# A change to a kernel

A Trainium2 kernel in raw Bass. Each change is traced through the code before it is run; then its result is given, and at the end why.

## The inputs

From the reference program:

~~~python
D_MODEL = 2048
BATCH = 1
SEQ = 256
DEPTH = 2
MIX_WIDTH = D_MODEL
HEAD_DIM = 128
ATTN_WIDTH = MIX_WIDTH // 2
N_HEADS = ATTN_WIDTH // HEAD_DIM
POOL_WIDTH = MIX_WIDTH - ATTN_WIDTH
POOL_WINDOWS = (2, 4, 8, 16)
N_POOL_GROUPS = len(POOL_WINDOWS)
POOL_GROUP = POOL_WIDTH // N_POOL_GROUPS
IN_WIDTH = 3 * ATTN_WIDTH + POOL_WIDTH
DILATED_CONFIGS = ((128, 1), (512, 4), (2048, 16))
Q_BLOCK = 64
ROPE_DIM = HEAD_DIM // 4
ROPE_THETA = 500000.0
D_FF = 4 * D_MODEL
EPS = 1e-6
NEG_BIG = -1e30
kernel_name = "hybrid_dilated_attn_multiscale_pool_encoder"
_drawn_inputs = setup_inputs
def setup_inputs(seed: int = 0) -> dict:
    key = jax.random.key(seed)
    ks = jax.random.split(key, 16)
    f32 = jnp.float32
    def gain(k, n):
        return 1.0 + 0.05 * jax.random.normal(k, (DEPTH, n), f32)
    x = jax.random.normal(ks[0], (BATCH, SEQ, D_MODEL), f32)
    positions = jnp.broadcast_to(jnp.arange(SEQ, dtype=jnp.int32), (BATCH, SEQ))
    return {
        "x": x,
        "positions": positions,
        "g_mix_pre": gain(ks[1], D_MODEL),
        "w_in": jax.random.normal(ks[2], (DEPTH, D_MODEL, IN_WIDTH), f32) * D_MODEL ** -0.5,
        "g_attn_out": gain(ks[3], ATTN_WIDTH),
        "w_pool": jax.random.normal(ks[4], (DEPTH, N_POOL_GROUPS, POOL_GROUP, POOL_GROUP), f32) * POOL_GROUP ** -0.5,
        "pool_scale": 1.0 + 0.1 * jax.random.normal(ks[5], (DEPTH, POOL_WIDTH), f32),
        "g_pool_out": gain(ks[6], POOL_WIDTH),
        "w_out": jax.random.normal(ks[7], (DEPTH, MIX_WIDTH, D_MODEL), f32) * MIX_WIDTH ** -0.5,
        "g_mix_post": gain(ks[8], D_MODEL),
        "g_ffn_pre": gain(ks[9], D_MODEL),
        "w_up": jax.random.normal(ks[10], (DEPTH, D_MODEL, D_FF), f32) * D_MODEL ** -0.5,
        "w_down": jax.random.normal(ks[11], (DEPTH, D_FF, D_MODEL), f32) * D_FF ** -0.5,
        "g_ffn_post": gain(ks[12], D_MODEL),
    }
def setup_inputs(seed=0):
    import zlib
    import numpy as np
    out = dict(_drawn_inputs(seed))
    spreads = {}
    factors = {}
    for name, (base, spread) in spreads.items():
        noise = np.random.default_rng([zlib.crc32(name.encode()), seed]).standard_normal(out[name].shape)
        drawn = base * np.exp(spread * noise) if base else spread * noise
        out[name] = __import__('jax').numpy.asarray(drawn.astype(out[name].dtype))
    for name, factor in factors.items():
        out[name] = (out[name] * factor).astype(out[name].dtype)
    return out
~~~

## The kernel

This version passes the check below. Parts that the changes do not touch are left out, as marked.

~~~python
import numpy as np
import concourse.bass as bass
from concourse import mybir
F32 = mybir.dt.float32
F32R = mybir.dt.float32r
I32 = mybir.dt.int32
ALU = mybir.AluOpType
ACT = mybir.ActivationFunctionType
AX = mybir.AxisListType
P = 128
D = 2048
SEQ = 256
DEPTH = 2
T = SEQ // P
HALF_W = D // 2
HEADS = HALF_W // 128
# ... lines 17 to 23 left out
CH = 512
# ... lines 25 to 28 left out
CHUNKS = D // CH
# ... lines 30 to 59 left out
POST_SLOT = {(1, 0, 3): 0, (1, 1, 2): 1, (1, 1, 3): 0, (0, 0, 3): 0, (0, 1, 3): 1}
LAST_LAYER = 2
EDGE = max(WINDOWS) // 2
RING = 2 * PAIRS
RAW = PAIRS
XG_SLOTS = 2
T_INIT = POST_LAYER // 2
def trunc_bits(v, bits):
    m, e = np.frexp(v)
    return float(np.ldexp(np.trunc(np.ldexp(m, bits)), int(e) - bits))
def build(nc, x_in, positions, g_mix_pre, w_in, g_attn_out, w_pool, pool_scale, g_pool_out,
          w_out, g_mix_post, g_ffn_pre, w_up, w_down, g_ffn_post, out):
    top = [((nc.sbuf_base + 31) // 32) * 32]
    def region(nbytes):
        at = top[0]
        top[0] += (nbytes + 31) // 32 * 32
        assert top[0] <= nc.sbuf_usable_end, top[0]
        return at
    def at(name, shape, dtype, offset):
        return nc.alloc_sbuf_tensor_at(name, shape, dtype, offset=offset)
    def own(name, shape, dtype=F32):
        return at(name, shape, dtype, region(4 * int(np.prod(shape[1:]))))
    x = own("x", [P, T, D])
    raw = own("raw", [P, RAW, 2 * CH])
    w_hi = own("w_hi", [P, RING, 2 * CH], F32R)
    w_lo = own("w_lo", [P, RING, 2 * CH], F32R)
# ... lines 86 to 96 stand in the diff
    wp_hi = at("wp_hi", [P, len(WINDOWS) * 2, GROUP], F32R, r_f)
    wp_lo = at("wp_lo", [P, len(WINDOWS) * 2, GROUP], F32R, r_f + 4 * (KT + 8) * SEQ)
    r_u = r_f + 4 * 8 * SEQ
    wide_row = SEQ + 2 * EDGE
    u_sum = [at(f"u_sum{n}", [P, 2, wide_row], F32, r_u + 8 * wide_row * n) for n in range(2)]
    rstd_row = at("rstd_row", [P, SEQ], F32, r_u + 16 * wide_row)
    u_t = at("u_t", [P, 8, wide_row], F32, r_u + 16 * wide_row + 4 * SEQ)
    y_sq = at("y_sq", [P, 2, 2 * SEQ], F32, r_f + 4 * KT * SEQ)
    y_sum = at("y_sum", [P, 2 * SEQ], F32, r_f + 4 * KT * SEQ + 16 * SEQ)
    r_acc = region(4 * T * D)
    acc = at("acc", [P, T, D], F32, r_acc)
    pooled_all = at("pooled_all", [P, 2 * len(WINDOWS), SEQ], F32, r_acc)
    pooled_hi = at("pooled_hi", [P, 2 * len(WINDOWS), SEQ], F32R, r_acc)
    tmp_i = at("tmp_i", [P, T, SEQ], I32, r_acc + 4 * D)
    tmp = [at(f"tmp{n}", [P, T, SEQ], F32, r_acc + 4 * D + 2048 * (n + 1)) for n in range(3)]
    r_qkv = region(4 * 6 * T * CH)
    assert r_qkv == r_acc + 4 * T * D
    proj = at("proj", [P, UNITS_A, T, CH], F32, r_acc + 4 * D)
    r_pooled = r_acc + 4 * D + 4 * 6 * T * CH
    pooled = at("pooled", [P, 2 * len(WINDOWS), SEQ], F32, r_pooled)
    pooled_lo = at("pooled_lo", [P, 2 * len(WINDOWS), SEQ], F32R, r_pooled)
    junk = at("junk", [P, CH], F32, r_qkv + 4 * T * CH)
    h_f = at("h_f", [P, T, 4, P], F32, r_qkv + 8 * T * CH)
    act_f = at("act_f", [P, T, CH], F32, r_qkv)
    r_post = region(4 * D)
    post_row = at("post_row", [P, D], F32, r_post)
    w_pool_s = at("w_pool_s", [P, len(WINDOWS) * 2, GROUP], F32, r_post)
    r_xg = region(4 * XG_SLOTS * CH)
    xg = at("xg", [P, XG_SLOTS, CH], F32, r_xg)
    rope_tmp = at("rope_tmp", [P, 4, 4, 4, ROPE // 2], F32, r_xg)
    ident = own("ident", [P, P])
    bias = own("bias", [P, T, SEQ])
    over_count = own("over_count", [P, len(WINDOWS), SEQ])
    rows_mix = at("rows_mix", [2 * KT, P], F32, r_f)
    rows_others = at("rows_others", [5 * KT, P], F32, r_f + 4 * P)
# ... lines 132 to 141 left out
    neg_max = own("neg_max", [P, HEADS, T])
    den = own("den", [P, HEADS, T])
    rden = own("rden", [P, HEADS, T])
# ... lines 145 to 152 left out
    acc_pair = [nc.alloc_psum_tensor(f"acc_pair{t}", [P, 2, CH], F32) for t in range(T)]
    acc_bank = [pair[:, 0, :] for pair in acc_pair]
    s_bank = [pair[:, 1, :] for pair in acc_pair]
    t_bank = [nc.alloc_psum_tensor(f"t_bank{n}", [P, CH], F32) for n in range(2)]
    o_bank = nc.alloc_psum_tensor("o_bank", [P, CH], F32)
    ssa_bank = nc.alloc_psum_tensor("ssa_bank", [P, CH], F32)
    sem = nc.alloc_semaphore
    gains_loaded, others_loaded, pos_loaded = (sem("gains_loaded"), sem("others_loaded"),
                                               sem("pos_loaded"))
    ones_made, warm_done = sem("ones_made"), sem("warm_done")
    x_loaded = [sem(f"x_loaded{n}") for n in range(2 * CHUNKS)]
    raw_loaded = [sem(f"raw_loaded{p}") for p in range(RAW)]
    raw_used, h_f_ready = sem("raw_used"), sem("h_f_ready")
    pool_w_loaded = sem("pool_w_loaded")
    post_row_loaded = sem("post_row_loaded")
    stored = sem("stored")
    hi_made, lo_made, w_used = sem("hi_made"), sem("lo_made"), sem("w_used")
    acc_done = sem("acc_done")
    acc_free = [sem(f"acc_free{t}") for t in range(T)]
    tb_done = [sem(f"tb_done{n}") for n in range(2)]
    tb_free = [sem(f"tb_free{n}") for n in range(2)]
    x_ready, xg_ready = sem("x_ready"), sem("xg_ready")
    st_hi, st_lo = sem("st_hi"), sem("st_lo")
    h_hi_made, h_lo_made = sem("h_hi_made"), sem("h_lo_made")
    sq_done, mean_ready, rstd_ready = sem("sq_done"), sem("mean_ready"), sem("rstd_ready")
    x_squared = sem("x_squared")
    post_ready, last_ready = sem("post_ready"), sem("last_ready")
    last_squared = sem("last_squared")
    f_ready, fhi_made, flo_made = sem("f_ready"), sem("fhi_made"), sem("flo_made")
    setup_done, gains_turned, gains_ready, gain_ready = (sem("setup_done"), sem("gains_turned"),
                                                         sem("gains_ready"), sem("gain_ready"))
    ident_made, table_step, count_ready, bias_ready = (sem("ident_made"), sem("table_step"),
                                                      sem("count_ready"), sem("bias_ready"))
    angle_ready, rope_table_ready = sem("angle_ready"), sem("rope_table_ready")
    row_done, row_ready = sem("row_done"), sem("row_ready")
    pooled_made, pooled_hi_made = sem("pooled_made"), sem("pooled_hi_made")
    wp_hi_made = sem("wp_hi_made")
    u_step, pooled_ready, y_done = sem("u_step"), sem("pooled_ready"), sem("y_done")
# ... lines 191 to 196 stand in the diff
    o_folded, ssa_done = sem("o_folded"), sem("ssa_done")
    def h_cols(t):
        return slice(t * P, (t + 1) * P)
    def c_cols(c):
        return slice(c * CH, (c + 1) * CH)
    def halves(row):
        return row.rearrange("p (a n) -> p a n", a=2)
    def in_turn(row):
        return row.rearrange("p (a n) -> p n a", a=2)
    def put_back(row):
        return row.rearrange("p (n a) -> p a n", a=2)
    ld = bass.ds
    def f_out(dst, u, t):
        return dst[:, ld(u * 4, 4), h_cols(t)]
    def f_part(dst, u, b):
        return dst[:, ld(u * 4 + 2 * b, 2), :]
    def h_pair(l, h, i):
        return 2 * (l * 16 + h * 8 + i)
    def result_stands(eng, t, result, hu):
        if t == 0:
            eng.wait_ge(acc_done, result + 1)
        else:
            eng.wait_ge(w_used, RING + PAIRS * hu + PAIRS)
    with nc.Block() as block:
        @block.sync
        def _(sp):
# ... lines 223 to 306 left out
        def _(pe):
            def pair(t, p, hu, half, hi, lo, k0, bank, first, last, result):
# ... lines 309 to 314 left out
                for k in range(2):
                    kt = k0 + 2 * p + k
                    xh, xl = hi[:, kt, h_cols(t)], lo[:, kt, h_cols(t)]
                    wh = in_turn(w_hi[:, slot, c_cols(k)])
                    wl = in_turn(w_lo[:, slot, c_cols(k)])
                    pe.matmul(bank[:, :], xh, wh, start=begin and k == 0, stop=False)
                    pe.matmul(bank[:, :], xh, wl, start=False, stop=False)
                    mm = pe.matmul(bank[:, :], xl, wh, start=False, stop=end and k == 1)
                if t == 1:
                    mm.then_inc(w_used, 1)
                elif end:
                    mm.then_inc(acc_done, 1)
# ... lines 327 to 334 left out
            def turned_unit(hu, result, before=None):
                for n in range(4):
# ... lines 337 to 339 left out
                    for p in range(PAIRS):
# ... lines 341 to 351 left out
                        for m, k, col in places:
                            x_hi = h_both[:, 2 * slot + k, 0, :]
                            mm = pe.matmul(acc_pair[b][:, m, 0:SEQ], w_lo[:, slot, col:col + P],
                                           x_hi.rearrange("p (a n) -> p n a", a=2),
                                           start=False, stop=(slot, k) == (7, 1))
                        if b == 1:
                            mm.then_inc(w_used, 1)
                    if (b, half) == (0, 1):
                        mm.then_inc(acc_done, 1)
            def h_turns(l, h, which):
                for i in which:
# ... lines 363 to 366 left out
                    for j in range(4):
                        tr = pe.transpose(t_bank[i % 2][:, h_cols(j)],
                                          x[:, t, c * CH + j * P:c * CH + (j + 1) * P],
                                          ident[:, :])
# ... lines 371 to 382 left out
            def idle_turns(n):
                for j in range(n):
                    pe.transpose(o_bank[:, h_cols(j % 4)], ident[:, :], ident[:, :])
# ... lines 386 to 388 left out
            pe.transpose(s_bank[0][:, 0:2 * KT], rows_mix[:, :], ident[0:2 * KT, 0:2 * KT]
                         ).then_inc(gains_turned, 1)
            def x_turn(t, c):
# ... lines 392 to 396 left out
                for j in range(4):
                    tr = pe.transpose(t_bank[t][:, h_cols(j)],
                                      x[:, t, c * CH + j * P:c * CH + (j + 1) * P], ident[:, :])
                tr.then_inc(tb_done[t], 1)
            def others_turn():
                pe.wait_ge(others_loaded, 16 * 4)
                pe.transpose(ssa_bank[:, 0:5 * KT], rows_others[:, :], ident[0:5 * KT, 0:5 * KT]
                             ).then_inc(gains_turned, 1)
            def first_slot(t, k):
                mm = pe.matmul(acc_bank[t][:, :], h_f[:, t, k, :], in_turn(raw[:, 0, c_cols(k)]),
                               start=k == 0, stop=False)
                if (t, k) == (1, 1):
                    mm.then_inc(raw_used, 1)
# ... lines 410 to 438 left out
            for l in range(DEPTH):
# ... lines 440 to 444 left out
                def spread_rstd(n, p):
                    if (n, p) == (0, 2):
                        pe.wait_ge(rstd_ready, T + l * RS_LAYER + RS_X1 + T)
                        for t in range(T):
                            mm = pe.matmul(o_bank[:, h_cols(t)],
                                           rstd[:, COL_X1 + t:COL_X1 + t + 1].to_broadcast([P, P]),
                                           ident[:, :], start=True, stop=True)
                        mm.then_inc(row_done, 1)
# ... lines 453 to 456 left out
                def pool_out(g):
# ... lines 458 to 460 left out
                    for m in range(2):
                        for ct in range(2):
                            out_m = s_bank[g % 2][:, m * SEQ:(m + 1) * SEQ]
                            wh, wl = (part[:, 2 * g + ct, m * P:(m + 1) * P] for part in (wp_hi, wp_lo))
                            ph, pl = (in_turn(part[:, 2 * g + ct, :]) for part in (pooled_hi, pooled_lo))
                            pe.matmul(out_m, wh, ph, start=ct == 0, stop=False)
                            pe.matmul(out_m, wl, ph, start=False, stop=False)
                            mm = pe.matmul(out_m, wh, pl, start=False, stop=ct == 1)
                    mm.then_inc(y_done, 1)
                def sum_y():
                    pe.wait_ge(y_folded, l + 1)
                    for t in range(T):
                        mm = pe.matmul(ssa_bank[:, T + t:T + t + 1], y_sum[:, h_cols(t)],
                                       ones[:, :], start=True, stop=True)
                    mm.then_inc(ssy_done, 1)
                def turn_qk(c):
                    if c == 0:
                        pe.wait_ge(rope_step, l * 12 + 12)
                    for e in range(2):
                        h = 2 * c + e
                        if c > 0:
                            pe.wait_ge(tb_free[e], l * 8 + 2 * c)
                        for n, first_unit in enumerate((2, 4)):
                            for t in range(T):
                                tr = pe.transpose(
                                    t_bank[e][:, n * SEQ + t * P:n * SEQ + (t + 1) * P],
                                    proj[:, first_unit + h // 4, t, h_cols(h % 4)], ident[:, :])
                        tr.then_inc(tb_done[e], 1)
                def scores(c):
                    for e in range(2):
                        pe.wait_ge(tb_free[e], l * 8 + 2 * c + 1)
                        if c == 0:
                            pe.wait_ge(y_lo_made, l * 4 + 3 + e)
# ... lines 494 to 502 stand in the diff
                        pe.wait_ge(prob_ready, l * HEADS + 2 * c + e + 1)
                        pe.wait_ge(tb_free[e], l * 8 + 2 * c + 1)
                        for kt in range(T):
# ... lines 506 to 512 stand in the diff
                        for t in range(T):
                            pe.wait_ge(acc_free[t], a0 + 8 + 1)
                    else:
                        pe.wait_ge(xg_ready, l * XG_LAYER + XG_O + c)
                        pe.wait_ge(o_squared, l * 4 + c)
                    for e in range(2):
                        h = 2 * c + e
                        pe.wait_ge(tb_free[e], l * 8 + 2 * c + 2)
                        for kt in range(T):
                            mm = pe.matmul(o_bank[:, e * SEQ:(e + 1) * SEQ],
                                           proj[:, 6 + h // 4, kt, h_cols(h % 4)],
                                           probs_t[:, e, kt, :], start=kt == 0, stop=kt == 1)
                    mm.then_inc(o_done, 1)
                def with_v0(n, p):
                    if (n, p) == (0, 2):
                        pool_out(0)
                        pool_out(1)
                    if (n, p) == (2, 2):
                        pool_out(2)
                        pool_out(3)
                def with_v1(n, p):
                    if (n, p) == (1, 2):
                        sum_y()
                    if (n, p) == (2, 2):
                        turn_qk(0)
# ... lines 538 to 555 left out
                for c0 in range(0, CHUNKS, 2):
                    for t in range(T):
                        for c in (c0, c0 + 1):
                            for p in range(PAIRS):
                                if c == 0 and t == 0:
                                    pe.wait_ge(st_lo, xg0 + XG_O + p + 1)
                                if (c, t, p) == (1, 0, 0):
                                    pe.wait_ge(score_ready, (l + 1) * HEADS)
                                pair(t, p, hu0 + HU_B2 + c, c % 2, f_hi, f_lo, 0,
                                     (acc_bank, s_bank)[c % 2][t], True, True,
                                     a0 + ACC_B2 + c - min(c, 1))
                                if (c, t, p) == (0, 0, 0):
                                    pe.wait_ge(o_folded, l + 1)
                                    for tt in range(T):
                                        mm = pe.matmul(ssa_bank[:, tt:tt + 1],
                                                       o_sqsum[:, h_cols(tt)], ones[:, :],
                                                       start=True, stop=True)
                                    mm.then_inc(ssa_done, 1)
# ... lines 574 to 577 left out
                def turn_f(t):
                    pe.wait_ge(f_ready, l * 32 + t + 1)
                    for j in range(4):
                        tr = pe.transpose(t_bank[t][:, h_cols(j)], act_f[:, t, h_cols(j)],
                                          ident[:, :])
# ... lines 583 to 617 left out
        def _(act):
            def split_hi(hu, half, which=range(PAIRS)):
                for p in which:
                    act.wait_ge(raw_loaded[p], hu * 16 + 16)
                    act.wait_ge(w_used, hu * PAIRS + p + 1)
                    act.copy(w_hi[:, half * PAIRS + p, :], raw[:, p, :]).then_inc(hi_made, 1)
            def h_hi_pair(bank, g, dst):
                for n in range(2):
                    for j in (2 * n, 2 * n + 1):
                        hi = act.mul(dst[:, j, :], bank[:, h_cols(j)],
                                     gain[:, g + j:g + j + 1])
                    hi.then_inc(h_hi_made, 1)
            def stationary_hi(i, dst, slot, k):
                act.wait_ge(xg_ready, i + 1)
                act.copy(dst, xg[:, slot, :].rearrange("p (k n) -> p k n", k=k)).then_inc(st_hi, 1)
            def h_chunks(l, h, which):
                for i in which:
                    t, c = i // CHUNKS, i % CHUNKS
                    act.wait_ge(tb_done[i % 2], l * TB_LAYER + (0, TB_H2)[h] + i // 2 + 1)
                    h_hi_pair(t_bank[i % 2], (G_MIX, G_FFN)[h] + 4 * c,
                              h_hi[:, 4 * c:4 * c + 4, h_cols(t)])
# ... lines 639 to 675 left out
            def h_first(t):
                act.wait_ge(h_f_ready, t + 1)
                act.copy(h_hi[:, 0:4, h_cols(t)], h_f[:, t, :, :]).then_inc(h_hi_made, 2)
            def h_chunk(t, c):
                act.wait_ge(tb_done[t], c + 1)
                h_hi_pair(t_bank[t], G_MIX + 4 * c, h_hi[:, 4 * c:4 * c + 4, h_cols(t)])
# ... lines 682 to 684 left out
            act.copy(warm[:, :], ones[:, :]).then_inc(warm_done, 1)
# ... lines 686 to 709 left out
            for l in range(DEPTH):
# ... lines 711 to 725 left out
                act.copy(rstd_row[:, :], o_bank[:, 0:SEQ]).then_inc(row_ready, 1)
                def pooling_hi(g):
                    if g == 0:
                        act.wait_ge(pool_w_loaded, l * 16 + 16)
                    act.copy(wp_hi[:, 2 * g:2 * g + 2, :], w_pool_s[:, 2 * g:2 * g + 2, :]
                             ).then_inc(wp_hi_made, 1)
                    act.wait_ge(pooled_made, l * 4 + g + 1)
                    act.copy(pooled_hi[:, 2 * g:2 * g + 2, :], pooled[:, 2 * g:2 * g + 2, :]
# ... lines 734 to 747 left out
                                   ).then_inc(rope_table_ready, 1)
                    act.activation(cos_t[:, :, :], rt[1][:, :, :], ACT.Sin
                                   ).then_inc(rope_table_ready, 1)
                def y_parts(g):
                    act.wait_ge(y_done, l * 4 + g + 1)
                    if g >= 2:
                        act.wait_ge(y_summed, l * 4 + g - 1)
                    for m in range(2):
                        col = G_SCALE + 2 * g + m
                        sq = act.activation(y_sq[:, g % 2, m * SEQ:(m + 1) * SEQ],
                                            s_bank[g % 2][:, m * SEQ:(m + 1) * SEQ], ACT.Square,
                                            scale=gain[:, col:col + 1])
                    sq.then_inc(y_squared, 1)
                    for m in range(2):
                        col = G_POOL + 2 * g + m
                        hi = act.mul(f_hi[:, 8 + 2 * g + m, :],
                                     s_bank[g % 2][:, m * SEQ:(m + 1) * SEQ], gain[:, col:col + 1])
                    hi.then_inc(y_hi_made, 1)
                y_parts(0)
                y_parts(1)
                split_hi(hu0 + 14, 0)
                y_parts(2)
                y_parts(3)
                take_proj(l, 6, 0)
                split_hi(hu0 + 15, 1)
                take_proj(l, 6, 1)
# ... lines 774 to 780 stand in the diff
                        act.wait_ge(max_ready, l * HEADS + h + 1)
                        for t in range(T):
                            ex = act.activation(probs[:, e, t, :], probs[:, e, t, :], ACT.Exp,
                                                bias=neg_max[:, h, t:t + 1],
                                                accum_out=den[:, h, t:t + 1])
                            ex.then_inc(exp_done, 1)
                split_hi(hu0 + 16, 0)
                take_qk(0)
                take_proj(l, 7, 0)
                exponentials(0)
                split_hi(hu0 + 17, 1, (0,))
                take_proj(l, 7, 1)
                def take_probs_t(c):
                    for e in range(2):
                        act.wait_ge(tb_done[e], l * TB_LAYER + TB_QK + 2 * c + 2)
                        act.copy(probs_t[:, e, :, :],
                                 t_bank[e][:, :].rearrange("p (k n) -> p k n", k=2)
                                 ).then_inc(tb_free[e], 1)
                def take_mix(t, c):
                    act.wait_ge(rstd_ready, T + l * RS_LAYER + RS_P + 1)
                    result_stands(act, t, a0 + ACC_B1 + c, hu0 + HU_B1 + c)
                    act.mul(halves(acc[:, t, c_cols(c)]), put_back(acc_bank[t]),
                            rstd[:, COL_P + t:COL_P + t + 1]).then_inc(acc_free[t], 1)
                for c in range(CHUNKS):
                    hu = hu0 + HU_B1 + c
                    take_probs_t(c)
                    act.wait_ge(o_done, l * 4 + c + 1)
                    if c > 0:
                        act.wait_ge(o_summed, l * 4 + c)
                    act.activation(o_sq[:, :], o_bank[:, :], ACT.Square).then_inc(o_squared, 1)
# ... lines 811 to 822 left out
                def post_square(base, n, result, t, c):
                    act.wait_ge(acc_free[t], 1 + result + 1)
                    act.wait_ge(sq_done, l * SQ_LAYER + base + n)
# ... lines 826 to 846 left out
                def f_chunk_hi(t):
                    act.wait_ge(tb_done[t], l * TB_LAYER + TB_F + 1)
                    act.copy(f_out(f_hi, 0, t), t_bank[t][:, :].rearrange("p (k n) -> p k n", k=4)
                             ).then_inc(fhi_made, 1)
                def turned_hi(g, u, b):
                    act.wait_ge(f_ready, l * 32 + g * 8 + u * 2 + b + 1)
                    act.copy(f_part(f_hi, u, b),
# ... lines 854 to 912 left out
        def _(dve):
            def split_lo(hu, half, which=range(PAIRS)):
                for p in which:
                    dve.wait_ge(hi_made, hu * PAIRS + p + 1)
                    slot = half * PAIRS + p
                    dve.tensor_tensor(w_lo[:, slot, :], raw[:, p, :],
                                      w_hi[:, slot, :].bitcast(F32), ALU.subtract
# ... lines 920 to 927 left out
            def mean(col, src):
                dve.tensor_scalar(src, src, 1.0 / D, EPS, ALU.mult, ALU.add,
                                  accum_out=mean_sq[:, col:col + 1]).then_inc(mean_ready, 1)
            def add_posts(l, h, which):
                for i in which:
# ... lines 933 to 935 left out
                    part = acc[:, t, c_cols(c)]
                    if (h, t, c) in POST_SLOT:
                        part = xg[:, POST_SLOT[h, t, c], :]
# ... lines 939 to 948 left out
                    for cols in parts:
                        at_x = x[:, t, c_cols(c)][:, cols]
                        dve.scalar_tensor_tensor(at_x, part[:, cols], rstd[:, col:col + 1], at_x,
                                                 ALU.mult, ALU.add).then_inc(x_ready, 1)
# ... lines 953 to 958 left out
            def h_chunks(l, h, which):
                for i in which:
                    t, c = i // CHUNKS, i % CHUNKS
                    g = (G_MIX, G_FFN)[h] + 4 * c
                    for n in range(2):
                        dve.wait_ge(h_hi_made, h_pair(l, h, i) + 2)
                        for j in (2 * n, 2 * n + 1):
                            lo = dve.scalar_tensor_tensor(
                                h_lo[:, 4 * c + j, h_cols(t)], t_bank[i % 2][:, h_cols(j)],
                                gain[:, g + j:g + j + 1],
                                h_hi[:, 4 * c + j, h_cols(t)].bitcast(F32),
                                ALU.mult, ALU.subtract)
                        lo.then_inc(h_lo_made, 1)
            def squares(l, which):
                for c in which:
# ... lines 974 to 979 left out
                    part = x[:, 1, c_cols(c)]
                    dve.scalar_tensor_tensor(xg[:, c % 2, :], part, 1.0, part, ALU.mult, ALU.mult,
# ... lines 982 to 1009 left out
            dve.tensor_copy(gain[:, G_MIX:G_MIX + KT], s_bank[0][:, 0:KT]).then_inc(gain_ready, 1)
            dve.tensor_copy(gains_d[:, 0, 0:DEPTH, :],
                            s_bank[0][:, 0:2 * KT].rearrange("p (l k) -> p l k", l=DEPTH)
                            ).then_inc(gains_ready, 1)
            dve.wait_ge(gain_ready, 1)
            def h_first(t):
                dve.wait_ge(tb_done[t], 1)
                dve.tensor_tensor(h_f[:, t, :, :],
                                  t_bank[t][:, :].rearrange("p (k n) -> p k n", k=4),
                                  gain[:, G_MIX:G_MIX + 4, None].to_broadcast([P, 4, P]), ALU.mult
                                  ).then_inc(h_f_ready, 1)
            def h_first_lo(t):
                dve.wait_ge(h_hi_made, 2 * t + 2)
                dve.tensor_tensor(h_lo[:, 0:4, h_cols(t)], h_f[:, t, :, :],
                                  h_hi[:, 0:4, h_cols(t)].bitcast(F32), ALU.subtract
                                  ).then_inc(h_lo_made, 2)
            def h_chunk(t, c):
                for n in range(2):
                    dve.wait_ge(h_hi_made, 2 * (2 * c + t) + 2)
                    for j in (2 * n, 2 * n + 1):
                        g = G_MIX + 4 * c + j
                        lo = dve.scalar_tensor_tensor(
                            h_lo[:, 4 * c + j, h_cols(t)], t_bank[t][:, h_cols(j)],
                            gain[:, g:g + 1], h_hi[:, 4 * c + j, h_cols(t)].bitcast(F32),
                            ALU.mult, ALU.subtract)
# ... lines 1035 to 1086 left out
            for l in range(DEPTH):
# ... lines 1088 to 1109 left out
                def turned_u(pos, b):
                    g = 2 * (pos - 1) + b
                    result_stands(dve, b, a0 + pos, hu0 + 2 * pos + 1)
                    dve.tensor_reduce(u_t[:, 2 * g:2 * g + 2, EDGE:EDGE + SEQ].rearrange(
# ... lines 1114 to 1116 left out
                                      AX.X, ALU.add).then_inc(acc_free[b], 1)
                def pool_rows(g):
# ... lines 1119 to 1125 left out
                    for n in range(g + 1):
# ... lines 1127 to 1129 left out
                        u_do(dve.tensor_tensor(nxt[:, :, lo:hi], now[:, :, lo - near:hi - near],
                                               now[:, :, lo + far:hi + far], ALU.add))
                        now = nxt
                    part = pooled_all[:, 2 * g:2 * g + 2, :]
                    u_do(dve.tensor_tensor(part, now[:, :, EDGE:EDGE + SEQ],
                                           over_count[:, g, None, :].to_broadcast([P, 2, SEQ]),
                                           ALU.mult))
                    dve.tensor_tensor(
                        pooled[:, 2 * g:2 * g + 2, :].rearrange("p k (a n) -> p k n a", a=2),
                        part.rearrange("p k (n a) -> p k n a", a=2),
                        inner.rearrange("p k (n a) -> p k n a", a=2), ALU.subtract
                        ).then_inc(pooled_made, 1)
                def pooled_rest(g):
                    dve.wait_ge(pooled_hi_made, l * 4 + g + 1)
                    dve.tensor_tensor(pooled_lo[:, 2 * g:2 * g + 2, :], pooled[:, 2 * g:2 * g + 2, :],
                                      pooled_hi[:, 2 * g:2 * g + 2, :].bitcast(F32), ALU.subtract
                                      ).then_inc(pooled_ready, 1)
                def pool_weights_lo(g):
                    dve.wait_ge(wp_hi_made, l * 4 + g + 1)
                    dve.tensor_tensor(wp_lo[:, 2 * g:2 * g + 2, :], w_pool_s[:, 2 * g:2 * g + 2, :],
                                      wp_hi[:, 2 * g:2 * g + 2, :].bitcast(F32), ALU.subtract
# ... lines 1151 to 1172 left out
                for t in range(T):
# ... lines 1174 to 1184 left out
                    dve.tensor_tensor(x1, rope_tmp[:, 0], rope_tmp[:, 1], ALU.subtract
                                      ).then_inc(rope_step, 1)
                    dve.tensor_tensor(x2, rope_tmp[:, 2], rope_tmp[:, 3], ALU.add
                                      ).then_inc(rope_step, 1)
                dve.wait_ge(rope_step, l * 12 + 12)
                def y_rest(g):
                    dve.wait_ge(y_hi_made, l * 4 + g + 1)
                    for m in range(2):
                        col = G_POOL + 2 * g + m
                        lo = dve.scalar_tensor_tensor(
                            f_lo[:, 8 + 2 * g + m, :], s_bank[g % 2][:, m * SEQ:(m + 1) * SEQ],
                            gain[:, col:col + 1], f_hi[:, 8 + 2 * g + m, :].bitcast(F32),
                            ALU.mult, ALU.subtract)
                    lo.then_inc(y_lo_made, 1)
                    if g == 0:
                        dve.tensor_copy(y_sum[:, :], y_sq[:, 0, :]).then_inc(y_summed, 1)
                    else:
                        dve.wait_ge(y_summed, l * 4 + g)
                        dve.tensor_tensor(y_sum[:, :], y_sum[:, :], y_sq[:, g % 2, :], ALU.add
                                          ).then_inc(y_summed, 1)
                    if g == 3:
                        dve.wait_ge(y_summed, l * 4 + 4)
                        dve.tensor_tensor(y_sum[:, 0:SEQ], y_sum[:, 0:SEQ], y_sum[:, SEQ:2 * SEQ],
                                          ALU.add).then_inc(y_folded, 1)
                y_rest(0)
                y_rest(1)
                split_lo(hu0 + 14, 0)
                y_rest(2)
                y_rest(3)
                split_lo(hu0 + 15, 1)
# ... lines 1215 to 1220 stand in the diff
                        dve.wait_ge(s_done, l * HEADS + h + 1)
                        if c > 0:
                            dve.wait_ge(tb_done[e], l * TB_LAYER + TB_QK + 2 * c)
                        dve.scalar_tensor_tensor(
                            probs[:, e].rearrange("p t n -> p (t n)"), s_bank[e][:, :],
                            float(P) ** -0.5, bias[:, :, :].rearrange("p t n -> p (t n)"),
                            ALU.mult, ALU.add).then_inc(score_ready, 1)
                        dve.wait_ge(score_ready, l * HEADS + h + 1)
                        dve.tensor_reduce(neg_max[:, h, :], probs[:, e, :, :], AX.X, ALU.max,
                                          negate=True).then_inc(max_ready, 1)
                def normalised(c):
                    for e in range(2):
                        h = 2 * c + e
                        dve.wait_ge(exp_done, l * 2 * HEADS + 2 * h + 2)
                        dve.reciprocal(rden[:, h, :], den[:, h, :]).then_inc(rden_ready, 1)
                        dve.wait_ge(rden_ready, l * HEADS + h + 1)
                        dve.tensor_scalar(probs[:, e, 0, :], probs[:, e, 0, :], rden[:, h, 0:1],
                                          None, ALU.mult)
# ... lines 1239 to 1250 stand in the diff
                        dve.tensor_copy(o_sqsum[:, :], o_sq[:, :]).then_inc(o_summed, 1)
                    else:
# ... lines 1253 to 1262 stand in the diff
                        normalised(c + 1)
                    split_lo(hu + 1, 1 - c % 2, (2, 3))
                    split_lo(hu + 2, c % 2, (0,))
                split_lo(hu0 + HU_B2 + 1, 1, (1, 2, 3))
                def mixed(t, c):
                    result_stands(dve, t, a0 + ACC_B2 + c, hu0 + HU_B2 + c)
                    dst = halves(acc[:, t, c_cols(c)])
                    dve.scalar_tensor_tensor(dst, put_back((acc_bank, s_bank)[c % 2][t]),
                                             rstd[:, COL_A + t:COL_A + t + 1],
                                             dst, ALU.mult, ALU.add
                                             ).then_inc(acc_free[t], 1)
                def mean_post(base, n, col, t, in_two=False):
                    dve.wait_ge(sq_done, l * SQ_LAYER + base + n + 1)
                    mean(col + t, ss_post[:, t, 0:CHUNKS + 1 if in_two else CHUNKS])
                dve.wait_ge(ssa_done, l + 1)
                dve.tensor_scalar(mean_sq[:, COL_A:COL_A + 2], ssa_bank[:, 0:2],
                                  1.0 / HALF_W, EPS, ALU.mult, ALU.add).then_inc(mean_ready, 1)
                dve.wait_ge(rstd_ready, T + l * RS_LAYER + RS_A + 1)
                mixed(0, 0)
                mixed(0, 1)
                split_lo(hu0 + HU_B2 + 2, 0)
                mixed(1, 0)
                split_lo(hu0 + HU_B2 + 3, 1)
                mixed(1, 1)
                hu_f = hu0 + HU_F
                mixed(0, 2)
# ... lines 1289 to 1301 left out
                def f_chunk_lo(t):
                    dve.wait_ge(fhi_made, l * 32 + t + 1)
                    dve.tensor_tensor(f_out(f_lo, 0, t),
                                      t_bank[t][:, :].rearrange("p (k n) -> p k n", k=4),
                                      f_out(f_hi, 0, t).bitcast(F32), ALU.subtract
                                      ).then_inc(flo_made, 1)
                def turned_square(g, u, b):
# ... lines 1309 to 1311 left out
                    dve.tensor_reduce(act_f[:, b, :].rearrange("p (k a n) -> p k a n", k=2, a=2),
                                      acc_pair[b][:, :, :].rearrange("p k (s n a) -> p k a n s",
                                                                     s=2, a=2),
                                      AX.X, ALU.add).then_inc(acc_free[b], 1)
# ... lines 1316 to 1318 left out
                def turned_lo(g, u, b):
                    dve.wait_ge(fhi_made, l * 32 + g * 8 + u * 2 + b + 1)
                    dve.tensor_tensor(f_part(f_lo, u, b),
                                      act_f[:, b, :].rearrange("p (k n) -> p k n", k=2),
                                      f_part(f_hi, u, b).bitcast(F32), ALU.subtract
                                      ).then_inc(flo_made, 1)
                def down_sum(g, c, t, first):
# ... lines 1326 to 1332 left out
                    else:
                        dve.scalar_tensor_tensor(dst, put_back(acc_bank[t]), over_mean, dst,
                                                 ALU.mult, ALU.add).then_inc(acc_free[t], 1)
                def group(g, first, last):
# ... lines 1337 to 1384 left out
                    if l == DEPTH - 1:
                        dve.wait_ge(acc_free[1], 1 + a0 + ACC_F + g * 8 + CHUNKS + c + 1)
                        part = acc[:, 1, D - CH // 2:D]
                        dve.scalar_tensor_tensor(xg[:, 0, 0:CH // 2], part, 1.0, part, ALU.mult,
# ... lines 1389 to 1404 left out
        def _(pool):
            def stationary_lo(i, hi, lo, slot, k):
                pool.wait_ge(st_hi, i + 1)
                pool.tensor_tensor(lo, xg[:, slot, :].rearrange("p (k n) -> p k n", k=k),
                                   hi.bitcast(F32), ALU.subtract).then_inc(st_lo, 1)
# ... lines 1410 to 1417 left out
            def post_gain(l, h, t, c):
                pool.wait_ge(sq_done, l * SQ_LAYER + (SQ_F, SQ_B2)[h]
                             + (ff_order, mix_order)[h](t, c) + 1)
                part = acc[:, t, c_cols(c)]
                pool.tensor_tensor(part, part, post_row[:, c_cols(c)], ALU.mult
# ... lines 1423 to 1430 left out
            pool.memset(ident[:, :], 0.0).then_inc(ident_made, 1)
# ... lines 1432 to 1434 left out
            pool.affine_select(ident[:, :], ident[:, :], [[-1, P]], ALU.not_equal, 1.0, base=0,
# ... lines 1436 to 1438 left out
            def step(ins):
                steps[0] += 1
                ins.then_inc(table_step, 1)
                pool.wait_ge(table_step, steps[0])
            def rope_tables():
# ... lines 1444 to 1456 left out
                for unit in (2.0 ** 20, 2.0 ** 9):
# ... lines 1458 to 1460 left out
                    step(pool.tensor_tensor(r, r, p2, ALU.subtract))
                    whole = unit / (2 * np.pi)
                    part = whole - round(whole)
                    c1 = trunc_bits(part, 12)
                    c2 = trunc_bits(part - c1, 12)
                    c3 = part - c1 - c2
                    step(pool.tensor_scalar(p2, p1, c1, None, ALU.mult))
                    step(pool.tensor_copy(q, p2))
                    step(pool.tensor_copy(ang, q))
                    step(pool.tensor_tensor(p2, p2, ang, ALU.subtract))
                    step(pool.tensor_tensor(turns, turns, p2, ALU.add))
                    for part in (c2, c3):
                        step(pool.tensor_scalar(p2, p1, float(part), None, ALU.mult))
                        step(pool.tensor_tensor(turns, turns, p2, ALU.add))
                step(pool.tensor_scalar(p1, r, float(1 / (2 * np.pi)), None, ALU.mult))
                step(pool.tensor_tensor(p1, p1, turns, ALU.add))
                step(pool.tensor_copy(q, p1))
                step(pool.tensor_copy(p1, q))
                c1 = trunc_bits(2 * np.pi, 16)
                c2 = trunc_bits(2 * np.pi - c1, 16)
                for part in (c1, c2, 2 * np.pi - c1 - c2):
                    step(pool.tensor_scalar(p2, p1, float(part), None, ALU.mult))
                    step(pool.tensor_tensor(r, r, p2, ALU.subtract))
                step(pool.tensor_scalar(p2, turns, float(2 * np.pi), None, ALU.mult))
                step(pool.tensor_tensor(r, r, p2, ALU.add))
                step(pool.tensor_scalar(ang, r, 3.1415925, -3.1415925, ALU.min, ALU.max))
                step(pool.tensor_scalar(p1, ang, 0.0, None, ALU.max))
                step(pool.tensor_scalar(p2, ang, 0.0, None, ALU.min))
                step(pool.tensor_tensor(p1, p1, p2, ALU.subtract))
                pool.tensor_scalar(theta_c, p1, -1.0, float(np.pi / 2), ALU.mult, ALU.add
                                   ).then_inc(angle_ready, 1)
# ... lines 1492 to 1498 stand in the diff
                step(pool.tensor_scalar(c, d, float(SEQ + 64), None, ALU.is_le))
                step(pool.tensor_tensor(c, c, m, ALU.mult))
                for dilation in (4, 16):
                    step(pool.tensor_scalar(tmp_i[:, :, :], d, 1.0 / dilation,
                                            -(dilation - 1) / (2.0 * dilation), ALU.mult, ALU.add))
                    step(pool.tensor_copy(m, tmp_i[:, :, :]))
                    step(pool.tensor_scalar(m, m, float(dilation), None, ALU.mult))
                    step(pool.tensor_tensor(m, d, m, ALU.subtract))
                    step(pool.tensor_scalar(m, m, 0.0, None, ALU.is_equal))
                    step(pool.tensor_tensor(c, c, m, ALU.add))
                step(pool.tensor_scalar(b, c, 0.0, NEG_BIG, ALU.is_equal, ALU.mult))
                for n in (2, 3):
                    step(pool.tensor_scalar(m, c, float(n), float(np.log(n)), ALU.is_equal,
                                            ALU.mult))
                    step(pool.tensor_tensor(b, b, m, ALU.add))
                pool.sem_inc(bias_ready, 1)
            def count_rows():
                for n, w in enumerate(WINDOWS):
                    h = w // 2
                    row = over_count[:, n, :]
                    step(pool.memset(row, 1.0 / w))
                    for i in range(h):
                        step(pool.memset(row[:, i:i + 1], 1.0 / (i + h)))
                    for i in range(SEQ - h + 1, SEQ):
                        step(pool.memset(row[:, i:i + 1], 1.0 / (SEQ - i + h)))
                pool.sem_inc(count_ready, 1)
# ... lines 1525 to 1570 left out
~~~

## The check

Each version is built for the chip and then run in the instruction-level simulator with its race detector on. The run must end, and the outputs must be finite and agree with the reference within bounds. A version can fail by a data race, a semaphore race, a deadlock, NaN or inf, wrong values, a read of memory that it has not written, or a refusal by the build. The simulator fills memory that was never written with NaN and refuses most reads of bytes that still belong to an earlier tile. The race detector takes semaphore waits and drains, with what follows from them, as order. Queue order serves between TensorE's matmuls and transposes, except in the row-tile case below; on another engine it does not order a compute instruction's write after an earlier compute instruction's read, whatever the distance. It also counts as data races, when nothing orders them, two engines on one PSUM bank and 32-partition quadrant, reads included; two matmuls from different row tiles of one tiling mode into one bank and quadrant; and two Pool instructions in which different Q7 cores both read or both write the same 16 partitions, the cores being counted from each operand's start partition. A wait on an engine's compute instruction covers its earlier compute instructions. Most reads of SBUF or PSUM bytes last written under another tensor's name are refused, padding included.

## Change 1, to the kernel above

~~~diff
--- before.py
+++ after.py
@@ -86,11 +86,12 @@
     r_h = region(2 * 4 * KT * SEQ)
     h_both = at("h_both", [P, KT, 2, SEQ], F32R, r_h)
     h_hi, h_lo = h_both[:, :, 0, :], h_both[:, :, 1, :]
-    qk_t = at("qk_t", [P, 2, 2 * SEQ], F32, r_h)
-    probs = at("probs", [P, 2, T, SEQ], F32, r_h + 4096)
-    probs_t = at("probs_t", [P, 2, T, SEQ], F32, r_h + 8192)
-    o_sq = at("o_sq", [P, 2 * SEQ], F32, r_h + 12288)
-    o_sqsum = at("o_sqsum", [P, 2 * SEQ], F32, r_h + 14336)
+    qk_hi = at("qk_hi", [P, 2, 2 * SEQ], F32R, r_h)
+    qk_lo = at("qk_lo", [P, 2, 2 * SEQ], F32R, r_h + 4096)
+    probs = at("probs", [P, 2, T, SEQ], F32, r_h + 8192)
+    probs_t = at("probs_t", [P, 2, T, SEQ], F32, r_h + 12288)
+    o_sq = at("o_sq", [P, 2 * SEQ], F32, r_h + 16384)
+    o_sqsum = at("o_sqsum", [P, 2 * SEQ], F32, r_h + 18432)
     r_f = region(2 * 4 * KT * SEQ)
     f_hi = at("f_hi", [P, KT, SEQ], F32R, r_f)
     f_lo = at("f_lo", [P, KT, SEQ], F32R, r_f + 4 * KT * SEQ)
@@ -191,6 +192,7 @@
     y_squared, y_hi_made, y_lo_made = sem("y_squared"), sem("y_hi_made"), sem("y_lo_made")
     y_summed, y_folded, ssy_done = sem("y_summed"), sem("y_folded"), sem("ssy_done")
     rope_step = sem("rope_step")
+    qk_hi_made = sem("qk_hi_made")
     s_done, score_ready, max_ready = sem("s_done"), sem("score_ready"), sem("max_ready")
     exp_done, rden_ready, prob_ready = sem("exp_done"), sem("rden_ready"), sem("prob_ready")
     o_done, o_squared, o_summed = sem("o_done"), sem("o_squared"), sem("o_summed")
@@ -494,9 +496,12 @@
                         else:
                             pe.wait_ge(score_ready, l * HEADS + 2 * c + e - 1)
                         for t in range(T):
-                            mm = pe.matmul(s_bank[e][:, t * SEQ:(t + 1) * SEQ],
-                                           qk_t[:, e, h_cols(t)], qk_t[:, e, SEQ:2 * SEQ],
-                                           start=True, stop=True)
+                            out_t = s_bank[e][:, t * SEQ:(t + 1) * SEQ]
+                            qh, ql = qk_hi[:, e, h_cols(t)], qk_lo[:, e, h_cols(t)]
+                            kh, kl = (in_turn(part[:, e, SEQ:2 * SEQ]) for part in (qk_hi, qk_lo))
+                            pe.matmul(out_t, qh, kh, start=True, stop=False)
+                            pe.matmul(out_t, qh, kl, start=False, stop=False)
+                            mm = pe.matmul(out_t, ql, kh, start=False, stop=True)
                         mm.then_inc(s_done, 1)
                 def turn_probs(c):
                     for e in range(2):
@@ -506,7 +511,8 @@
                             for t in range(T):
                                 tr = pe.transpose(
                                     t_bank[e][:, kt * SEQ + t * P:kt * SEQ + (t + 1) * P],
-                                    probs[:, e, t, h_cols(kt)], ident[:, :])
+                                    probs[:, e, t, :].rearrange("p (n a) -> p a n", a=2)[:, kt, :],
+                                    ident[:, :])
                         tr.then_inc(tb_done[e], 1)
                 def mix_values(c):
                     if c == 0:
@@ -774,7 +780,7 @@
                 def take_qk(c):
                     for e in range(2):
                         act.wait_ge(tb_done[e], l * TB_LAYER + TB_QK + 2 * c + 1)
-                        act.copy(qk_t[:, e, :], t_bank[e][:, :]).then_inc(tb_free[e], 1)
+                        act.copy(qk_hi[:, e, :], t_bank[e][:, :]).then_inc(qk_hi_made, 1)
                 def exponentials(c):
                     for e in range(2):
                         h = 2 * c + e
@@ -1215,6 +1221,12 @@
                 dve.wait_ge(ssy_done, l + 1)
                 dve.tensor_scalar(mean_sq[:, COL_P:COL_P + 2], ssa_bank[:, T:2 * T],
                                   1.0 / HALF_W, EPS, ALU.mult, ALU.add).then_inc(mean_ready, 1)
+                def qk_rest(c):
+                    for e in range(2):
+                        dve.wait_ge(qk_hi_made, l * HEADS + 2 * c + e + 1)
+                        dve.tensor_tensor(qk_lo[:, e, :], t_bank[e][:, :],
+                                          qk_hi[:, e, :].bitcast(F32), ALU.subtract
+                                          ).then_inc(tb_free[e], 1)
                 def masked_scores(c):
                     for e in range(2):
                         h = 2 * c + e
@@ -1239,12 +1251,17 @@
                         dve.tensor_scalar(probs[:, e, 1, :], probs[:, e, 1, :], rden[:, h, 1:2],
                                           None, ALU.mult).then_inc(prob_ready, 1)
                 split_lo(hu0 + 16, 0)
+                qk_rest(0)
                 dve.wait_ge(bias_ready, 1)
                 masked_scores(0)
                 normalised(0)
                 split_lo(hu0 + 17, 1, (0,))
                 for c in range(CHUNKS):
                     hu = hu0 + HU_B1 + c
+                    if c == CHUNKS - 1:
+                        dve.wait_ge(o_summed, l * 4 + 4)
+                        dve.tensor_tensor(o_sqsum[:, 0:SEQ], o_sqsum[:, 0:SEQ],
+                                          o_sqsum[:, SEQ:2 * SEQ], ALU.add).then_inc(o_folded, 1)
                     dve.wait_ge(o_squared, l * 4 + c + 1)
                     scaled(xg0 + XG_O + c, c % 2, o_bank, G_ATTN + 2 * c, 2)
                     if c == 0:
@@ -1253,10 +1270,8 @@
                         dve.wait_ge(o_summed, l * 4 + c)
                         dve.tensor_tensor(o_sqsum[:, :], o_sqsum[:, :], o_sq[:, :], ALU.add
                                           ).then_inc(o_summed, 1)
-                    if c == CHUNKS - 1:
-                        dve.wait_ge(o_summed, l * 4 + 4)
-                        dve.tensor_tensor(o_sqsum[:, 0:SEQ], o_sqsum[:, 0:SEQ],
-                                          o_sqsum[:, SEQ:2 * SEQ], ALU.add).then_inc(o_folded, 1)
+                    if c + 1 < CHUNKS:
+                        qk_rest(c + 1)
                     split_lo(hu + 1, 1 - c % 2, (1,))
                     if c + 1 < CHUNKS:
                         masked_scores(c + 1)
@@ -1492,7 +1507,7 @@
             def bias_table():
                 b = bias[:, :, :]
                 d, m, c = (a[:, :, :] for a in tmp)
-                step(pool.iota(tmp_i[:, :, :], [[-P, T], [1, SEQ]], base=SEQ,
+                step(pool.iota(tmp_i[:, :, :], [[-P, T], [1, P], [P, T]], base=SEQ,
                                channel_multiplier=-1))
                 step(pool.tensor_copy(d, tmp_i[:, :, :]))
                 step(pool.tensor_scalar(m, d, float(SEQ - 64), None, ALU.is_ge))
~~~

### Trace

Step 1. Inventory, in diff order.
- Layout at `r_h`: `qk_t` becomes `qk_hi` (0..4096) and `qk_lo` (4096..8192), both F32R; `probs` moves to 8192, `probs_t` to 12288, `o_sq` to 16384, `o_sqsum` to 18432.
- New semaphore `qk_hi_made`.
- `scores`: three F32R matmuls per `t` into `s_bank[e]`, keys read through `in_turn`.
- `turn_probs`: stationary slice becomes every second column of `probs`.
- `take_qk`: ACT writes `qk_hi` and increments `qk_hi_made`, no longer `tb_free[e]`.
- New DVE `qk_rest`: reads `t_bank[e]` and `qk_hi`, writes `qk_lo`, increments `tb_free[e]`.
- DVE: `qk_rest(0)` before `masked_scores(0)`; the `o_folded` block moves to the head of the last loop trip; `qk_rest(c + 1)` added.
- `bias_table`: iota pattern gets three dims.

Step 2. Space. The region is `2 * 4 * KT * SEQ` = 32768 bytes with KT = 16. `o_sqsum` ends at 18432 + 2048 = 20480. It fits, and no total grows.

Step 3. Do the new tensors overwrite `h_both` bytes still in use? One kt takes 2 * 256 * 4 = 2048 bytes, so `qk_hi` covers kt 0..1, `qk_lo` kt 2..3, and `probs` kt 4..5. `turn_qk(0)` is issued at `(n, p) == (2, 2)` of the v1 unit, and ACT waits for its `tb_done`. If n counts (t, half) in that order, that point is t = 1, first half, with kt 0..3 already issued. The Trainium skill's TensorE matmul page states that matmuls start and complete in program order, so `tb_done` then covers kt 0..3. The n mapping is in left-out lines. `probs` is written only after `s_done`, from scores that depend on `tb_free`; the place of the `scores(0)` call is left out too. No fault can be shown from these lines.

Step 4. Scores. `out_t` is 256 fp32 columns, and t = 0 and t = 1 halve one 2 KiB bank. The t = 0 group is complete when t = 1 begins with `start=True`; only bits are cleared, not data. Operands are all F32R: hi from an ACT copy, lo from a DVE subtract. `qk_hi[:, e, h_cols(t)]` is 128 columns. `in_turn` gives column 2n + a = key a * 128 + n, 256 elements, matching `out_t`. The product is hi*hi + hi*lo + lo*hi, the same three terms as `pair`.

Step 5. Is the key order consistent downstream? The iota is -128t + n + 128a + 256 - p, in order (t, n, a), so position 2n + a holds key n + 128a. The total is 2 * 128 * 2 = 512 elements, equal to `tmp_i`'s T * SEQ. Max and exp-sum are order-free. `turn_probs` with `"p (n a) -> p a n"` and index kt takes keys 128kt + n, and `mix_values` pairs that with `proj[..., kt, ...]`. Values agree. Whether the builder takes a three-dim pattern against a two-dim free shape is unknown and is not presumed a refusal.

Step 6. `tb_free[e]` counts. Per c: one from `qk_rest(c)`, one from `take_probs_t(c)`. For l = 0, c = 0, `scores` waits for 1, met by `qk_rest(0)`; `mix_values` waits for 2. For c = 1, `turn_qk` waits for 2, `scores` for 3. The DVE and ACT increments are separated by scores, softmax and turn, so no wait can be met by the other one early. In `qk_rest`, `qk_hi_made` is waited at l * 8 + 2c + e + 1: 1, 2 for c = 0, then 7, 8 for c = 3; ACT makes eight per layer. DVE reads `t_bank[e]` only after ACT's copy completed, so the two engines do not share the bank at once.

Step 7. Reuse of `qk_hi`/`qk_lo` for c + 1. ACT's overwrite waits for `tb_done` of the next turn; the turn's printed wait is `tb_free` = 2c, which needs `take_probs_t` of the previous c, which follows `scores` of it through `prob_ready`. The readers are finished before the overwrite.

Step 8. The moved block. At c = 3 the DVE queue now runs first:
`dve.wait_ge(o_summed, l * 4 + 4)`
then the fold, and only afterwards `dve.wait_ge(o_squared, ...)`, `scaled`, and the addition carrying `.then_inc(o_summed, 1)`. Who raises `o_summed`? The `c == 0` copy and the `else` addition, once per trip. For l = 0: after c = 0 it is 1, after c = 1 it is 2, after c = 2 it is 3. At the head of c = 3 the value is 3 and the wait asks for 4.

Step 9. Could another engine supply the fourth? ACT only waits on it: `act.wait_ge(o_summed, l * 4 + c)` before `o_sq` is rewritten. The earlier arrangement waited for l * 4 + 4 directly after the fourth addition, and c = 1 waits for l * 4 + 1, so one increment per trip is the accounting. A hidden extra increment would have to land between these, and none is printed. The fourth increment therefore sits behind the wait in the same in-order queue. DVE stops for ever.

Step 10. Consequences. PE's `pe.wait_ge(o_folded, l + 1)` in the B2 phase never passes, and neither do the weight splits that need `w_lo` from DVE. Even without the stop, the fold would lack the c = 3 squares, but that state is never reached.

Step 11. The other new DVE call, `qk_rest(c + 1)`, needs ACT's `take_qk(c + 1)`, whose call site in the loop is in left-out lines. DVE has already finished the `o_summed` increment of trip c by then, so no printed ACT wait depends on something behind it. It closes for c = 0, 1, 2; at c = 3 it is skipped.

Step 12. Weighing. The self-wait at l = 0, c = 3 holds on every schedule: 3 increments against a threshold of 4. The overlay under `h_both`, which rests on unseen lines, and the iota pattern are only possible concerns. The version is expected to stop in a deadlock on the Vector queue in the first layer.

Verdict before the run: it deadlocks (chance of passing: 3 in 100).

### Result

The version deadlocked.

~~~text
DeadlockException: Deadlock detected!
simulate(): machine quiescent with 9 timeline(s) still parked — deadlock:
  Core 0: DVE waits for an instruction of its own.
  The program has branches, so an instruction said to be still to come may never run.
  Core 0: DVE is stuck at I-10731 (TensorTensor, kernel.py:1263): o_summed (Sem182) is 3 and must be >= 4. DVE I-10736 (TensorTensor, kernel.py:1271) would add 1, but comes 3 instructions after this wait, on the same engine; 4 more instructions would add to it.
  Core 0: PE is stuck at I-2665 (EventSemaphore, just before kernel.py:322): acc_free0 (Sem126) is 12 and must be >= 13. ACT I-8356 (Activation, kernel.py:808) would add 1, but comes 8 instructions after I-8344, where ACT is stuck; 40 more instructions would add to it.
  Core 0: ACT is stuck at I-8344 (TensorCopy, kernel.py:638): xg_ready (Sem133) is 3 and must be >= 4. DVE I-10734 (TensorTensor, kernel.py:929) would add 1, but comes 2 instructions after I-10731, where DVE is stuck; 4 more instructions would add to it.
  Core 0: PL is stuck at I-12940 (TensorTensor, kernel.py:1423): st_hi (Sem134) is 3 and must be >= 4. ACT I-8344 (TensorCopy, kernel.py:638) would add 1, but ACT is stuck at it; 4 more instructions would add to it.
  Core 0: SP is stuck at I-13076 (FusedRegOps, just before kernel.py:233): lo_made (Sem123) is
~~~

## Trying a fix

Step 8 found it: DVE at I-10731 sees `o_summed` at 3 and needs 4, which I-10736 supplies behind it. PE, ACT and PL are parked downstream; the SP line is cut. The repair puts the fold back behind the fourth addition, so it also includes the last squares.

~~~diff
--- before.py
+++ after.py
@@ -1259,8 +1259,4 @@
                 for c in range(CHUNKS):
                     hu = hu0 + HU_B1 + c
-                    if c == CHUNKS - 1:
-                        dve.wait_ge(o_summed, l * 4 + 4)
-                        dve.tensor_tensor(o_sqsum[:, 0:SEQ], o_sqsum[:, 0:SEQ],
-                                          o_sqsum[:, SEQ:2 * SEQ], ALU.add).then_inc(o_folded, 1)
                     dve.wait_ge(o_squared, l * 4 + c + 1)
                     scaled(xg0 + XG_O + c, c % 2, o_bank, G_ATTN + 2 * c, 2)
@@ -1271,4 +1267,8 @@
                         dve.tensor_tensor(o_sqsum[:, :], o_sqsum[:, :], o_sq[:, :], ALU.add
                                           ).then_inc(o_summed, 1)
+                    if c == CHUNKS - 1:
+                        dve.wait_ge(o_summed, l * 4 + 4)
+                        dve.tensor_tensor(o_sqsum[:, 0:SEQ], o_sqsum[:, 0:SEQ],
+                                          o_sqsum[:, SEQ:2 * SEQ], ALU.add).then_inc(o_folded, 1)
                     if c + 1 < CHUNKS:
                         qk_rest(c + 1)
~~~

The fourth addition now precedes the wait for `l * 4 + 4` on the DVE queue, and `o_folded` still rises once per layer. No count or space total changes. The remaining risk is a fault that the stop hid: an overlay under `h_both` in the second layer, or wrong values from the new key order. The printed orders and the iota arithmetic agree, so a pass is likely. Chance of passing: 88 in 100.

The patched version passed the check.

The run shows that the patched version holds no further fault that this check finds; it was not run on a chip. The patch cures the fault: the last addition is issued before the wait that needs it, and no order is added. It gives up only the early place of the fold, which could not stand, since the fold needs the squares of c = 3. The split queries and keys, the key order and the iota stay.

## Why change 1 failed

The deciding rule comes from the code and the message: an engine's wait cannot be met by an instruction behind it in its own queue. Before the change, the fold stood after the addition of the last trip, so the increment it waited for was always issued first. A chip would hang too, since the Trainium skill's page on debugging hangs lists an unsatisfiable set of semaphore waits as a cause (not run).

The trace in hindsight. The trace's forecast was right, by the real cause. Steps 8 and 9 decided it, and both hold. Step 3 rested on left-out lines for the `(n, p)` mapping and the place of `scores(0)`, step 11 for the call of `take_qk(c + 1)`, and step 5 left the three-dim iota open. The patched version keeps all of these and passes, which settles those doubts for the build and the simulator. The early fold that step 10 names as a second fault behind the stop is gone from the patched version. PE's wait on `o_folded` was not the reported stop: PE is held earlier on `acc_free0`.

To carry over. When a block with a semaphore wait is moved earlier in an engine's queue, count the increments completed at its new place and check whether the one it needs is issued later in the same engine's queue.
